# A change to a kernel

A Trainium2 kernel in raw Bass for eight cores. Each change is traced through the code before it is run; then its result is given, and at the end why.

## The inputs

From the reference program:

~~~python
D_MODEL = 1024
BATCH = 8
SEQ = 4096
DEPTH = 2
N_MIXERS = 2
D_FF = 2816
CONV_WIDTH = 31
ATTN_GROUPS = ((128, 1), (512, 4), (2048, 16))
N_GROUPS = len(ATTN_GROUPS)
HEADS_PER_GROUP = 8
HEAD_DIM = 128
QKV_COLS = N_GROUPS * 3 * HEADS_PER_GROUP * HEAD_DIM
ATTN_OUT = HEADS_PER_GROUP * HEAD_DIM
ATTN_BLOCK = 128
NORM_EPS = 1e-6
N_CONV_LAYERS = (DEPTH + N_MIXERS - 1) // N_MIXERS
N_ATTN_LAYERS = DEPTH // N_MIXERS
kernel_name = "hybrid_conformer_conv_dilated_attn_macaron"
def setup_inputs(seed: int = 0) -> dict:
    key = jax.random.key(seed)
    ks = jax.random.split(key, 16)
    nrm = lambda k, shape, scale: jax.random.normal(k, shape, jnp.float32) * scale
    return {
        "x": nrm(ks[0], (BATCH, SEQ, D_MODEL), 1.0),
        "norm_g": 1.0 + nrm(ks[1], (DEPTH, 3, D_MODEL), 0.02),
        "ffn_w_in": nrm(ks[2], (DEPTH, 2, D_MODEL, 2 * D_FF), D_MODEL ** -0.5),
        "ffn_w_out": nrm(ks[3], (DEPTH, 2, D_FF, D_MODEL), D_FF ** -0.5),
        "conv_w_pw1": nrm(ks[4], (N_CONV_LAYERS, D_MODEL, 2 * D_MODEL), D_MODEL ** -0.5),
        "conv_b_pw1": nrm(ks[5], (N_CONV_LAYERS, 2 * D_MODEL), 0.01),
        "conv_w_dw": nrm(ks[6], (N_CONV_LAYERS, CONV_WIDTH, D_MODEL), CONV_WIDTH ** -0.5),
        "conv_b_dw": nrm(ks[7], (N_CONV_LAYERS, D_MODEL), 0.01),
        "conv_norm_g": 1.0 + nrm(ks[8], (N_CONV_LAYERS, D_MODEL), 0.02),
        "conv_w_pw2": nrm(ks[9], (N_CONV_LAYERS, D_MODEL, D_MODEL), D_MODEL ** -0.5),
        "conv_b_pw2": nrm(ks[10], (N_CONV_LAYERS, D_MODEL), 0.01),
        "attn_w_qkv": nrm(ks[11], (N_ATTN_LAYERS, D_MODEL, QKV_COLS), D_MODEL ** -0.5),
        "attn_q_norm": 1.0 + nrm(ks[12], (N_ATTN_LAYERS, N_GROUPS, HEAD_DIM), 0.02),
        "attn_k_norm": 1.0 + nrm(ks[13], (N_ATTN_LAYERS, N_GROUPS, HEAD_DIM), 0.02),
        "attn_w_o": nrm(ks[14], (N_ATTN_LAYERS, ATTN_OUT, D_MODEL), ATTN_OUT ** -0.5),
    }
~~~

## The kernel

This version passes the check below. Parts that the changes do not touch are left out, as marked.

~~~python
import contextlib
import numpy as np
import concourse.bass as bass
import concourse.mybir as mybir
from concourse.bass_utils import run_bass_kernel_spmd
F32 = mybir.dt.float32
BF16 = mybir.dt.bfloat16
AF = mybir.ActivationFunctionType
ALU = mybir.AluOpType
P = 128
D = 1024
DC = 8
FF = 2816
FC = 22
T = 512
S = 4096
NT = S // T
NP = NT // 2
NHEAD = 8
# ... lines 20 to 22 left out
SH = 9
TW = SH * P
UH = 8
UW = UH + 256
# ... lines 27 to 38 left out
RING6 = (0, 1, 2, 3, 4, 5)
# ... lines 40 to 51 left out
class Kern:
# ... lines 53 to 59 left out
        self.at = {}
        self.sg_keys = []
        self.build()
    def sem(self, name):
        return self.nc.alloc_semaphore(name=name)
    def dram_in(self, name, shape, dt=F32):
        return self.nc.dram_tensor(name, list(shape), dt, kind="ExternalInput").ap()
# ... lines 67 to 134 left out
    def take(self, key, banks, frees=1):
        before = []
# ... lines 137 to 143 left out
        self.at[key] = (lead, self.nfull[lead], self.nfree[lead])
        return before
    def ring(self, ring, n=1):
        i = self.pos.get(ring, 0)
        self.pos[ring] = i + n
        return [ring[(i + j) % len(ring)] for j in range(n)]
    def full(self, key):
        b, f, r = self.at[key]
        return self.bank_full[b], f
    def free(self, key):
        b, f, r = self.at[key]
        return self.bank_free[b], r
    def bank(self, key):
        return self.ps[:, self.at[key][0], :]
    def claim(self, e, key, banks, frees=1):
        for k in self.take(key, banks, frees):
            e.wait_ge(*self.free(k))
        return self.ps[:, banks[0], :]
# ... lines 162 to 182 left out
    def slot_free(self, e, kind, k):
        r = RA if kind == "A" else RB
        if k >= r:
            e.wait_ge(*self.full(self.at[kind, k - r]))
# ... lines 187 to 195 left out
    def sp_fill(self, e, m):
        kind, k, idx = self.seq[m]
        r = RA if kind == "A" else RB
        if m < self.ncast:
            src = self.d_wa[idx] if kind == "A" else self.d_wb[idx]
            for i, c0, w in self.parts_of[m]:
                if i >= RS:
                    e.wait_ge(self.s_cast, i - RS + 1)
                e.dma_start(out=self.stage[i % RS][:, 0:w], in_=src[:, c0:c0 + w]).then_inc(self.s_st[i % RS], 16)
# ... lines 205 to 229 left out
    def sp_late_load(self, e, n):
# ... lines 231 to 238 left out
        src = self.d_wa[idx] if kind == "A" else self.d_wb[idx]
        e.dma_start(out=self.stage[i][:, 0:w], in_=src[:, c0:c0 + w]).then_inc(self.s_late_in[i], 16)
# ... lines 241 to 259 left out
    def build(self):
        nc = self.nc
        self.d_x = self.dram_in("x", [NT, P, DC * T])
        d_cols = self.dram_in("cols", [P, 144])
# ... lines 264 to 268 left out
        self.d_out = nc.dram_tensor("out", [NT, P, DC * T], F32, kind="ExternalOutput").ap()
        self.wA = nc.dram_tensor("wA", [NA, P, 2048], BF16).ap()
        self.wB = nc.dram_tensor("wB", [NB, P, FF], BF16).ap()
        self.xs = nc.dram_tensor("xs", [NT, P, DC * T], F32).ap()
        self.qk_s = nc.dram_tensor("qk_s", [3, NHEAD, 2, P, S], BF16).ap()
        self.v_s = nc.dram_tensor("v_s", [3, NHEAD, P, S], BF16).ap()
# ... lines 275 to 281 stand in the diff
        self.s_slot = {"A": [self.sem(f"slotA_loaded{i}") for i in range(RA)],
                       "B": [self.sem(f"slotB_loaded{i}") for i in range(RB)]}
        self.s_cst = {"A": [self.sem(f"cast_storedA{i}") for i in range(RA)],
                      "B": [self.sem(f"cast_storedB{i}") for i in range(RB)]}
# ... lines 286 to 300 left out
        self.s_xs = [self.sem(f"xs_stored{i}") for i in range(2)]
        self.s_tmade = self.sem("table_made")
        self.s_tst = [self.sem(f"table_stored{i}") for i in range(2)]
        self.s_dg = [self.sem(f"table_loaded{i}") for i in range(RD)]
# ... lines 305 to 313 stand in the diff
        self.s_zs = self.sem("conv_silu")
        self.s_v = [[self.sem(f"v_read{s}_{k}") for k in range(4)] for s in range(2)]
        self.s_sqh = self.sem("qk_square")
        self.s_r2 = self.sem("qk_rstd")
        self.s_qst = [self.sem(f"qk_stored{i}") for i in range(RQ)]
        self.s_vst = [self.sem(f"v_stored{i}") for i in range(2)]
        with contextlib.ExitStack() as top:
            sb = lambda name, shape, dt: top.enter_context(nc.sbuf_tensor(name, list(shape), dt))
            self.ps = top.enter_context(nc.psum_tensor("ps", [P, 8, 512], F32))
            self.ident_b = sb("ident_b", [P, P], BF16)
            self.onesd_b = sb("onesd_b", [P, P], BF16)
            self.ones_b = sb("ones_b", [P, P], BF16)
            self.cols = sb("cols_t", [P, 144], F32)
# ... lines 327 to 330 left out
            self.g32 = self.cols[:, 0:48].rearrange("p (d g) -> p d g", g=6)
            self.bcol = self.cols[:, 48:72].rearrange("p (d g) -> p d g", g=3)
            self.cvb = self.cols[:, 72:104]
            self.cvg = self.cols[:, 104:136]
            self.qkcol = self.cols[:, 136:142]
            with contextlib.ExitStack() as es:
                sb1 = lambda name, shape, dt: es.enter_context(nc.sbuf_tensor(name, list(shape), dt))
                self.setup(sb1("sqf", [P, 2 * P + 32], F32), d_cols, d_sq)
            with contextlib.ExitStack() as es:
                sbp = lambda name, shape, dt: es.enter_context(nc.sbuf_tensor("p1_" + name, list(shape), dt))
# ... lines 341 to 368 left out
    def setup(self, sqf, d_cols, d_sq):
        nc = self.nc
        def sp(e):
            e.dma_start(out=self.cols[:, :], in_=d_cols).then_inc(self.s_setup[0], 16)
            e.dma_start(out=sqf[:, :], in_=d_sq).then_inc(self.s_setup[1], 16)
        def pool(e):
            e.memset(self.ones_b[:, :], 1.0).then_inc(self.s_const, 1)
            e.memset(self.epsc[:, 0:1], float(D * EPS)).then_inc(self.s_const, 1)
# ... lines 377 to 379 left out
            e.tensor_copy(out=self.onesd_b[:, :], in_=sqf[:, P:2 * P]).then_inc(self.s_const, 1)
            e.tensor_copy(out=self.i32[:, :], in_=sqf[:, 2 * P:2 * P + 32]).then_inc(self.s_const, 1)
        def dve(e):
            e.wait_ge(self.s_setup[0], 16)
            e.tensor_scalar(out=self.cols[:, 0:48], in0=self.cols[:, 0:48], scalar1=float(np.sqrt(D)),
                            scalar2=None, op0=ALU.mult).then_inc(self.s_const, 1)
            e.tensor_scalar(out=self.cols[:, 104:136], in0=self.cols[:, 104:136], scalar1=float(np.sqrt(D)),
                            scalar2=None, op0=ALU.mult).then_inc(self.s_const, 1)
# ... lines 388 to 393 left out
    def alloc_common(self, sbp, ns):
        self.slotsA = sbp("slotsA", [P, RA * 2048], BF16)
        self.slotsB = sbp("slotsB", [P, RB * FF], BF16)
        self.xT = [sbp(f"xT{i}", [P, DC, T], F32) for i in range(ns)]
        self.sq = [[sbp(f"sq{s}{i}", [P, T], F32) for i in range(2)] for s in range(2)]
        self.acc = [sbp(f"acc{i}", [P, T], F32) for i in range(2)]
        self.accb = [sbp(f"accb{i}", [P, T], BF16) for i in range(2)]
        self.h = [sbp(f"h{i}", [P, DC, T], BF16) for i in range(2)]
        self.rstd = [sbp(f"rstd{i}", [P, T], F32) for i in range(2)]
        self.Gf = sbp("G", [P, 2 * FC * T], BF16)
        self.G = [self.Gf[:, i * FC * T:(i + 1) * FC * T].rearrange("p (j t) -> p j t", t=T) for i in range(2)]
        self.sg = [sbp(f"sg{i}", [P, T], F32) for i in range(3)]
    def alloc_phase1(self, sbp):
        self.stage = [sbp(f"stage{i}", [P, PART], F32) for i in range(RS)]
        self.late = [self.stage[3 + i][:, :].bitcast(BF16) for i in range(2)]
        self.U = sbp("U", [P, CG, UW], BF16)
        self.wcol = self.U[:, :, :].rearrange("p g m -> p (g m)")[:, 0:2 * CG * 36].bitcast(F32)
        own = sbp("tables", [P, 8 * TW], BF16)
        self.tab = [own[:, i * TW:(i + 1) * TW] for i in range(8)]
        self.tab += [self.Gf[:, 16384 + i * TW:16384 + (i + 1) * TW] for i in range(RD - 8)]
        self.h0 = [own[:, i * 4096:(i + 1) * 4096].rearrange("p (d t) -> p d t", t=T) for i in range(2)]
# ... lines 415 to 420 stand in the diff
        self.qst = [self.Gf[:, 9216 + i * 1024:9216 + (i + 1) * 1024] for i in range(RQ)]
        self.vst = [self.Gf[:, 13312 + i * 4096:13312 + (i + 1) * 4096] for i in range(2)]
    def act_square(self, e, s, n, dc, src):
        if dc == 0:
            if n:
                e.wait_ge(self.s_acc[s], 7 * n)
            e.activation(out=self.acc[s][:, :], in_=src, func=AF.Square).then_inc(self.s_sq[s], 1)
# ... lines 428 to 431 left out
        e.activation(out=self.sq[s][q % 2][:, :], in_=src, func=AF.Square).then_inc(self.s_sq[s], 1)
    def pool_sum(self, e, s, n, dc):
# ... lines 434 to 439 left out
        dst = self.acc[s]
        if dc == DC - 1:
            dst = self.accb[s]
            if n:
                e.wait_ge(*self.full(("ones", s, n - 1)))
        e.tensor_tensor(out=dst[:, :], in0=self.acc[s][:, :], in1=self.sq[s][q % 2][:, :], op=ALU.add).then_inc(self.s_acc[s], 1)
    def pe_ones(self, e, s, n, ring):
        key = ("ones", s, n)
        o = self.claim(e, key, self.ring(ring))
        e.wait_ge(self.s_acc[s], 7 * (n + 1))
        e.matmul(o, self.ones_b[:, :], self.accb[s][:, :], start=True, stop=True).then_inc(self.full(key)[0], 1)
# ... lines 451 to 455 left out
    def act_rstd(self, e, s, n):
        key = ("ones", s, n)
# ... lines 458 to 462 left out
        e.activation(out=r[:, :], in_=self.bank(key), func=AF.Ln, bias=self.epsc[:, 0:1]).then_inc(self.free(key)[0], 1)
        e.wait_ge(*self.free(key))
        e.activation(out=r[:, :], in_=r[:, :], func=AF.Exp, scale=-0.5).then_inc(self.s_rstd[s], 1)
    def dve_h(self, e, s, n, dc, xT, gi):
        if dc == 0:
            e.wait_ge(self.s_rstd[s], n + 1)
        e.scalar_tensor_tensor(out=self.h[s][:, dc, :], in0=xT[:, dc, :], scalar=self.g32[:, dc, gi:gi + 1],
                               in1=self.rstd[s][:, :], op0=ALU.mult, op1=ALU.mult).then_inc(self.s_h[s], 1)
# ... lines 471 to 502 left out
    def pe_in_set(self, e, p, st, s, js, k0, n):
        units = []
        for j in js:
            self.ready(e, "A", k0 + j)
            for half in (0, 1):
                key = ("i", p, st, s, j, half)
                units.append((key, self.blk(k0 + j), half))
                if n is None:
                    o = self.claim(e, key, self.ring(RING6))
                    for dc in range(DC):
                        ins = e.matmul(o, units[-1][1][:, dc, half * 128:(half + 1) * 128], self.h[s][:, dc, :],
                                       start=(dc == 0), stop=(dc == DC - 1))
                    ins.then_inc(self.full(key)[0], 1)
# ... lines 516 to 519 left out
        for dc in range(DC):
            e.wait_ge(self.s_h[s], 8 * n + dc + 1)
            for key, w, half in units:
                if dc == 0:
                    self.claim(e, key, self.ring(RING6))
                ins = e.matmul(self.bank(key), w[:, dc, half * 128:(half + 1) * 128], self.h[s][:, dc, :],
                               start=(dc == 0), stop=(dc == DC - 1))
                if dc == DC - 1:
                    ins.then_inc(self.full(key)[0], 1)
            if dc == 2 and s == 0 and (st != "F0" or p == 0):
                self.pe_ones(e, 1, n, Y2)
    def pe_out(self, e, p, st):
        k0 = self.b0(p, st)
        for gi in range(4):
            for s in (0, 1):
                for dc in (2 * gi, 2 * gi + 1):
# ... lines 536 to 538 left out
                    o = self.claim(e, key, self.ring(Y2))
                    for j in range(FC):
                        if dc == 0:
                            e.wait_ge(*self.free(("i", p, st, s, j, 1)))
                        ins = e.matmul(o, w[:, j, :], self.G[s][:, j, :], start=(j == 0), stop=(j == FC - 1))
                        if (gi, s, dc, j) == (3, 1, 6, 13) and st != "F3":
                            self.pe_ones(e, 0, self.ev(p, st), RING6)
                    ins.then_inc(self.full(key)[0], 1)
            for dc in (2 * gi, 2 * gi + 1):
                self.at["B", k0 + dc] = ("y", p, st, 1, dc)
    def pe_conv(self, e, p):
        for g in range(CG):
            m = p * CG + g
# ... lines 552 to 562 stand in the diff
                ins = e.matmul(o, w[:, sh * P:(sh + 1) * P], self.U[:, g, UH - sh:UH - sh + 256], start=(sh == 0), stop=(sh == SH - 1))
            if g % 2 == 1:
# ... lines 565 to 573 stand in the diff
    def dcount(self, p, g):
        per = len(range(g % RD, CG, RD))
        return p * per + g // RD + 1
    def pe_co(self, e, p):
        k0 = self.b0(p, "CO")
        wv = lambda dc: self.slot("B", k0 + dc // 2)[:, 0:2048].rearrange("p (q a c) -> p q a c", q=2, c=128)[:, dc % 2]
        for b in range(4):
# ... lines 581 to 587 stand in the diff
                    self.claim(e, key, self.ring(RING6))
                ins = e.matmul(self.bank(key), wv(dc)[:, c, :], self.h[0][:, c, :], start=(c == 0), stop=(c == DC - 1))
                if c == DC - 1:
                    ins.then_inc(self.full(key)[0], 1)
        for s, dcs in ((0, (6, 7)), (1, range(DC))):
            for dc in dcs:
                key = ("c", p, s, dc)
# ... lines 595 to 601 stand in the diff
                    self.pe_ones(e, 0, self.ev(p, "CO"), RING6)
        for b in range(4):
            self.at["B", k0 + b] = ("c", p, 1, 2 * b + 1)
    def pe_qk_mm(self, e, p, u, s, banks):
# ... lines 606 to 610 left out
        for dc in range(DC):
# ... lines 612 to 615 left out
            ins = e.matmul(self.ps[:, banks[s], :], w[:, dc, which * 128:(which + 1) * 128], h[s][:, dc, :],
                           start=(dc == 0), stop=(dc == DC - 1))
        if s == 1:
            ins.then_inc(self.full(("q1", p, u))[0], 1)
    def pe_qk_ones(self, e, p, u):
        key = ("q2", p, u)
        v = p * NU + u
        banks = self.ring(Y2, 2)
        self.claim(e, key, banks)
        e.wait_ge(self.s_sqh, v + 1)
        for s in (0, 1):
            ins = e.matmul(self.ps[:, banks[s], :], self.ones_b[:, :], self.sqh[v % 3][:, s * T:(s + 1) * T], start=True, stop=True)
        ins.then_inc(self.full(key)[0], 1)
    def pe_qk(self, e, p):
        k0 = self.a0(p, "Q")
        lead = []
        self.pos[RING6] = 0
# ... lines 633 to 658 left out
    def pe_v(self, e, p):
        k0 = self.a0(p, "V")
        for d in range(6):
# ... lines 662 to 667 left out
            for s in (0, 1):
                for b in range(4):
                    key = ("v", p, d, s, b)
                    o = self.claim(e, key, self.ring(RING6))
                    for dc in range(DC):
                        ins = e.matmul(o, h[s][:, dc, b * 128:(b + 1) * 128], w[:, dc], start=(dc == 0), stop=(dc == DC - 1))
                    ins.then_inc(self.full(key)[0], 1)
# ... lines 675 to 677 left out
    def act_p1(self, e):
        self.sgi = {k: i for i, k in enumerate(self.sg_keys)}
        self.after_setup(e)
        for s in range(2):
            for i, (a, b) in enumerate(((0, 2), (2, 8))):
                e.dma_start(out=self.xT[s][:, a:b, :].rearrange("p a t -> p (a t)"),
                            in_=self.d_x[s][:, a * T:b * T]).then_inc(self.s_x0[s][i], 16)
# ... lines 685 to 713 left out
    def act_in(self, e, p, st):
# ... lines 715 to 717 left out
        for s, j in self.units(st):
# ... lines 719 to 724 left out
            if st == "CI":
                e.activation(out=self.sg[v % 3][:, :], in_=self.bank(b), func=AF.Sigmoid,
                             bias=self.bcol[:, j, 1:2]).then_inc(self.free(b)[0], 1)
                if s == 1 and j >= 1:
                    self.act_u_store(e, p, j - 1)
                if s == 1 and j >= 2:
                    self.act_U(e, p, j - 2)
            else:
                e.activation(out=self.sg[v % 3][:, :], in_=self.bank(b), func=AF.Silu).then_inc(self.free(b)[0], 1)
# ... lines 734 to 747 stand in the diff
    def act_out(self, e, p, st):
        n = self.ev(p, st)
        for gi in range(4):
            for s in (0, 1):
                for dc in (2 * gi, 2 * gi + 1):
                    if (s, dc) == (1, 6):
                        self.act_rstd(e, 0, n)
                    e.wait_ge(*self.free(("y", p, st, s, dc)))
# ... lines 756 to 775 stand in the diff
        if p:
            e.wait_ge(self.s_zn, 8 * p)
        e.activation(out=self.zr[:, :], in_=self.bank(key)[:, 0:256], func=AF.Ln, bias=self.epsc[:, 0:1]).then_inc(self.free(key)[0], 1)
        e.wait_ge(*self.free(key))
        e.activation(out=self.zr[:, :], in_=self.zr[:, :], func=AF.Exp, scale=-0.5).then_inc(self.s_zr, 1)
        self.act_warm(e, AF.Silu)
        for m in range(8):
# ... lines 783 to 785 left out
            e.wait_ge(self.s_ust[i], self.ust_count(p, m + 8))
            e.activation(out=self.ust[i][:, :].rearrange("p (g m) -> p g m", g=8),
# ... lines 788 to 799 left out
    def act_qk(self, e, p):
        self.act_rstd(e, 1, self.ev_in(p, "Q"))
        for u in range(NU + 1):
            if u < NU:
                key = ("q1", p, u)
                v = p * NU + u
                b = self.at[key][0]
# ... lines 807 to 809 left out
                e.activation(out=self.sqh[v % 3].rearrange("p (s t) -> p s t", s=2), in_=self.ps[:, b:b + 2, :],
                             func=AF.Square).then_inc(self.s_sqh, 1)
            if 0 <= u - 1 < NU:
# ... lines 813 to 819 left out
                e.activation(out=r.rearrange("p (s t) -> p s t", s=2), in_=self.ps[:, b:b + 2, :], func=AF.Ln,
                             bias=self.epsc[:, 1:2]).then_inc(self.free(key)[0], 1)
                e.wait_ge(*self.free(key))
                e.activation(out=r, in_=r, func=AF.Exp, scale=-0.5).then_inc(self.s_r2, 1)
    def sp_qk_store(self, e, p, u):
# ... lines 825 to 828 left out
        dst = self.qk_s[g, hh, which]
        if g == 0:
            e.dma_start(out=dst[:, p * 1024:(p + 1) * 1024], in_=self.qst[v % RQ]).then_inc(self.s_qst[v % RQ], 16)
# ... lines 832 to 845 left out
    def act_v_store(self, e, p, d):
        g, half = QG[d // 2], d % 2
        src = self.vst[d % 2]
        e.wait_ge(*self.free(("v", p, d, 1, 3)))
        if g == 2:
            for hh in range(4):
                e.dma_start(out=self.v2_s[half * 4 + hh, p * 256:(p + 1) * 256].rearrange("(s m) c -> m s c", s=2),
                            in_=src[:, hh * 1024:(hh + 1) * 1024].rearrange("m (s c) -> m s c", s=2)).then_inc(self.s_vst[d % 2], 16)
        else:
            e.dma_start(out=self.v_s[g, half * 4:half * 4 + 4, :, p * 1024:(p + 1) * 1024].rearrange("h m c -> m h c"),
                        in_=src.rearrange("m (h c) -> m h c", h=4)).then_inc(self.s_vst[d % 2], 16)
    def vst_count(self, p, d):
        per = 2 * 16 + 64
        before = {0: 0, 1: 0, 2: 16, 3: 16, 4: 80, 5: 80}[d]
# ... lines 860 to 877 left out
    def dve_in(self, e, p, st, gi=None):
# ... lines 879 to 884 left out
        for s, j in self.units(st):
# ... lines 886 to 888 left out
            e.tensor_tensor(out=self.G[s][:, j, :], in0=self.bank(u), in1=self.sg[self.sgi[u] % 3][:, :],
                            op=ALU.mult).then_inc(self.free(u)[0], 1)
# ... lines 891 to 897 left out
    def dve_out(self, e, p, st, gi):
        n = self.ev(p, st) if gi is not None else None
        for g2 in range(4):
            for s in (0, 1):
                for dc in (2 * g2, 2 * g2 + 1):
# ... lines 903 to 905 left out
                    e.scalar_tensor_tensor(out=x[:, dc, :], in0=self.bank(key), scalar=0.5, in1=x[:, dc, :],
                                           op0=ALU.mult, op1=ALU.add).then_inc(self.free(key)[0], 1)
# ... lines 908 to 913 left out
    def dve_ci(self, e, p):
# ... lines 915 to 917 left out
        for s, c in self.units("CI"):
# ... lines 919 to 921 left out
            i = c % 4
            if s == 0 and (p or c >= 4):
                e.wait_ge(self.s_ust[i], self.ust_count(p, c))
            e.scalar_tensor_tensor(out=self.ust[i][:, :].rearrange("p (q s m) -> p s q m", q=4, s=2)[:, s],
                                   in0=self.bank(a).rearrange("p (q m) -> p q m", q=4), scalar=self.bcol[:, c, 0:1],
                                   in1=self.sg[self.sgi[g] % 3][:, :].rearrange("p (q m) -> p q m", q=4),
                                   op0=ALU.add, op1=ALU.mult).then_inc(self.free(a)[0], 1)
    def dve_conv(self, e, p):
# ... lines 930 to 954 stand in the diff
            for dc in range(DC):
                key = ("c", p, s, dc)
                e.wait_ge(*self.full(key))
                e.scalar_tensor_tensor(out=self.xT[s][:, dc, :], in0=self.bank(key), scalar=self.bcol[:, dc, 2:3],
                                       in1=self.xT[s][:, dc, :], op0=ALU.add, op1=ALU.add).then_inc(self.free(key)[0], 1)
# ... lines 960 to 962 left out
    def dve_qk(self, e, p):
# ... lines 964 to 966 left out
        for u in range(NU):
# ... lines 968 to 971 left out
            b = self.at[key][0]
# ... lines 973 to 976 left out
            for s in (0, 1):
# ... lines 978 to 982 left out
                e.scalar_tensor_tensor(out=out, in0=self.ps[:, b + s, :].rearrange("p (q m) -> p q m", q=4),
                                       scalar=self.qkcol[:, col:col + 1],
                                       in1=self.r2[v % 3][:, s * T:(s + 1) * T].rearrange("p (q m) -> p q m", q=4),
                                       op0=ALU.mult, op1=ALU.mult).then_inc(self.free(key)[0], 1)
    def dve_v(self, e, p):
        for d in range(6):
            if p or d >= 2:
                e.wait_ge(self.s_vst[d % 2], self.vst_count(p, d))
            for s in (0, 1):
                for b in range(4):
# ... lines 993 to 995 left out
                    e.tensor_copy(out=self.vst[d % 2].rearrange("p (h c) -> p h c", h=4)[:, :, o:o + 128],
                                  in_=self.bank(key).rearrange("p (h c) -> p h c", h=4)).then_inc(self.free(key)[0], 1)
# ... lines 998 to 1026 left out
    def pool_in(self, e, p, st):
        if st == "CI":
            if p:
                e.wait_ge(*self.full(("cv", p - 1, 15)))
                e.tensor_copy(out=self.U[:, :, 0:UH], in_=self.U[:, :, 256:UW]).then_inc(self.s_halo, 1)
            else:
                e.wait_ge(self.s_tmade, CG)
                e.memset(self.U[:, :, 0:UH], 0.0).then_inc(self.s_halo, 1)
# ... lines 1035 to 1042 left out
    def pool_table(self, e, g):
# ... lines 1044 to 1047 left out
        e.tensor_tensor(out=self.tab[g % 2].rearrange("p (x c) -> p x c", c=32),
                        in0=self.i32[:, :].unsqueeze(1).to_broadcast([P, 36, 32]),
                        in1=self.wcol[:, g * 36:(g + 1) * 36].unsqueeze(2).to_broadcast([P, 36, 32]),
                        op=ALU.mult).then_inc(self.s_tmade, 1)
    def pool_out(self, e, p, st):
        first = self.place["B", self.b0(p, st)]
        for gi in range(4):
            for s in (0, 1):
                for dc in (2 * gi, 2 * gi + 1):
                    self.pool_sum(e, s, self.ev(p, st), dc)
# ... lines 1058 to 1070 stand in the diff
            e.tensor_tensor(out=dst[:, :], in0=self.sg[2][:, :], in1=self.sg[c % 2][:, :], op=ALU.add).then_inc(self.s_zacc, 1)
    def pool_co(self, e, p):
        for s in (0, 1):
            for dc in range(DC):
# ... lines 1075 to 1087 left out
    def pool_v(self, e, p):
        first = self.place["A", self.a0(p, "V")]
        for d in range(6):
            self.pool_casts(e, self.reach(first + 2 * d))
            if d in (1, 2) and p + 1 < NP:
                for dc in range(DC):
                    self.pool_sum(e, d - 1, self.ev(p + 1, "X"), dc)
    def sp_p1(self, e):
        self.after_setup(e)
        e.dma_start(out=self.wcol, in_=self.d_wcol).then_inc(self.s_wcol, 16)
        for p in range(NP):
            self.late_n = 0
            at = lambda st: self.place["A", self.a0(p, st)]
# ... lines 1101 to 1130 left out
        for s in (0, 1):
            e.wait_ge(self.s_xs[s], 16 * NP)
# ... lines 1133 to 1150 left out
    def sp_table(self, e, p, g):
        i = g % RD
        if g >= RD:
            e.wait_ge(*self.full(("cv", p, (g - RD) // 2)))
        elif i >= 8:
            e.wait_ge(*self.full(("y", p, "F0", 1, DC - 1)))
        elif p:
# ... lines 1158 to 1161 left out
    def vo_store(self, e, p, m, q):
        s, k = divmod(m, 4)
        e.dma_start(out=self.vo_d[2 * p + s][:, 8 * k:8 * k + 8, q, :],
                    in_=self.ust[m % 4][q * 32:(q + 1) * 32, :].rearrange("r (g m) -> r g m", g=8)).then_inc(self.s_ust[m % 4], 16)
    def sp_vo_store(self, e, p, m):
        e.wait_ge(self.s_zs, 8 * p + m + 1)
        for q in (0, 1):
            self.vo_store(e, p, m, q)
# ... lines 1170 to 1179 stand in the diff
        self.qb = [[sbp(f"q{g}{i}", [P, S], BF16) for i in range(2)] for g in range(3)]
        self.kb = [[sbp(f"k{g}{i}", [P, S], BF16) for i in range(2)] for g in range(3)]
        self.vb = [[sbp(f"v{g}{i}", [P, S], BF16) for i in range(2)] for g in range(3)]
        self.Pt = [sbp(f"Pt{i}", [P, 1024], BF16) for i in range(4)]
        self.og = sbp("og", [P, S], F32)
        self.lg = sbp("lg", [P, S], F32)
        self.lt = [sbp(f"lt{i}", [P, T], F32) for i in range(2)]
        self.ot = [sbp(f"ot{i}", [P, T], F32) for i in range(2)]
        self.aost = [sbp(f"aost{i}", [P, T], BF16) for i in range(4)]
# ... lines 1189 to 1258 left out
    def pe_scores(self, e, un):
# ... lines 1260 to 1266 left out
        key = ("s", un)
        banks = self.ring(S4, 2)
        self.claim(e, key, banks)
        if g == 2:
            for t in (0, 1):
# ... lines 1272 to 1276 left out
                ins = e.matmul(o[:, 0:384], self.ident_b[:, :], self.mask[:, 4, 0:384], start=False, stop=True)
        else:
            for kk, qc, kp, kc, vp, vc in self.blocks(un):
# ... lines 1280 to 1283 left out
                if kk % 2 == 1:
                    m = 2 * g + (1 if x == 0 and (g == 1 or kk == 1) else 0)
                    ins = e.matmul(self.ps[:, banks[kk // 2], :], self.ident_b[:, :], self.mask[:, m, :], start=False, stop=True)
        ins.then_inc(self.full(key)[0], 1)
    def pe_pv(self, e, un, n):
# ... lines 1289 to 1301 left out
        if g == 2:
            pv = pt[:, 0:768].rearrange("p (t c) -> p t c", t=2)
            for t in (0, 1):
                vo = lambda b: v[:, ((b * 4 + 2 * a2 + t) * 4 + x) * 128:((b * 4 + 2 * a2 + t) * 4 + x + 1) * 128]
                e.matmul(o[:, t * 256:t * 256 + 256], vo(0), pv[:, t, 0:256], start=(t == 0), stop=False)
                ins = e.matmul(o[:, t * 256 + 128:t * 256 + 256], vo(1), pv[:, t, 256:384], start=False, stop=(t == 1))
            ins.then_inc(self.full(ko)[0], 1)
# ... lines 1309 to 1319 left out
        for kk, qc, kp, kc, vp, vc in self.blocks(un):
            e.matmul(ov[:, kk], v[:, vp * 128:(vp + 1) * 128], pv[:, kk, 0], start=(g == 0 and kk == 0), stop=False)
            ins = e.matmul(ov[:, kk], v[:, vc * 128:(vc + 1) * 128], pv[:, kk, 1], start=False, stop=(g == 1 and kk == 3))
        if g == 1:
            ins.then_inc(self.full(ko)[0], 1)
        for w in (0, 1):
# ... lines 1326 to 1328 left out
            ins = e.matmul(l, self.ones_b[:, :], rhs, start=(g == 0 and w == 0), stop=(g == 1 and w == 1))
        if g == 1:
            ins.then_inc(self.full(kl)[0], 1)
# ... lines 1332 to 1369 left out
    def dve_p2(self, e):
        e.wait_ge(self.s_maskb, 19)
        n = 0
        for hh in range(NHEAD):
            for x in range(4):
                for a2 in (0, 1):
# ... lines 1376 to 1383 left out
                    e.tensor_copy(out=self.og[:, c:c + 512], in_=self.bank(("o", un))).then_inc(self.free(("o", un))[0], 1)
                    e.wait_ge(*self.full(("l", un)))
                    e.tensor_copy(out=self.lg[:, c:c + 512], in_=self.bank(("l", un))).then_inc(self.free(("l", un))[0], 1)
# ... lines 1387 to 1390 left out
            for i in range(NT):
# ... lines 1392 to 1397 left out
                e.tensor_tensor(out=view(self.lt[n % 2][:, :]), in0=view(self.bank(kl)), in1=kept(self.lg), op=ALU.add).then_inc(self.free(kl)[0], 1)
# ... lines 1399 to 1401 left out
                e.tensor_tensor(out=view(self.ot[n % 2][:, :]), in0=view(self.bank(ko)), in1=kept(self.og), op=ALU.add).then_inc(self.free(ko)[0], 1)
# ... lines 1403 to 1408 left out
    def dve_fin(self, e, n):
# ... lines 1410 to 1413 left out
        e.tensor_tensor(out=self.aost[n % 4][:, :], in0=self.ot[n % 2][:, :], in1=self.lt[n % 2][:, :], op=ALU.mult).then_inc(self.s_ao, 1)
# ... lines 1415 to 1428 left out
    def sp_p3(self, e):
# ... lines 1430 to 1437 left out
        for i in range(4):
            e.wait_ge(self.s_out[i], 64 * NP // 2)
# ... lines 1440 to 1445 left out
    def pe_wo(self, e, p):
        k0 = self.b0(p, "WO")
        for s in (0, 1):
            for dc in range(DC):
# ... lines 1450 to 1455 left out
                for hh in range(NHEAD):
                    ins = e.matmul(o, w[:, hh, :], self.aot[s][:, hh, :], start=(hh == 0), stop=(hh == NHEAD - 1))
                ins.then_inc(self.full(key)[0], 1)
# ... lines 1459 to 1480 left out
    def dve_p3(self, e):
        for p in range(NP):
            n = self.ev(p, "WO")
            for s in (0, 1):
                i = 2 * p + s
                e.wait_ge(self.s_x3[i % 4], 16 * (p // 2 + 1))
                for dc in range(DC):
# ... lines 1488 to 1490 left out
                    e.tensor_tensor(out=x, in0=self.bank(key), in1=x, op=ALU.add).then_inc(self.free(key)[0], 1)
# ... lines 1492 to 1496 left out
    def pool_p3(self, e):
        for p in range(NP):
# ... lines 1499 to 1502 left out
def make_in_maps(inputs):
    f = lambda a: np.ascontiguousarray(np.asarray(a, dtype=np.float32))
    win = f(inputs["ffn_w_in"]).reshape(4, D, 2 * FF)
    wout = f(inputs["ffn_w_out"]).reshape(4, FF, D)
    pw1, pw2 = f(inputs["conv_w_pw1"]).reshape(D, 2 * D), f(inputs["conv_w_pw2"]).reshape(D, D)
    qkv, wo = f(inputs["attn_w_qkv"]).reshape(D, 9216), f(inputs["attn_w_o"]).reshape(D, D)
    def two(w, ca, cb):
        return np.concatenate([w[:, ca:ca + 128], w[:, cb:cb + 128]], axis=1).reshape(DC, P, 256).transpose(1, 0, 2).reshape(P, 2048)
    wa = np.zeros((NA, P, 2048), np.float32)
# ... lines 1512 to 1517 stand in the diff
        for hh in range(8):
            wa[96 + 8 * g + hh] = two(qkv, g * 3072 + hh * 128, g * 3072 + 1024 + hh * 128)
        for j in range(4):
            c0 = g * 3072 + 2048 + j * 256
            wa[120 + 4 * g + j] = two(qkv, c0, c0 + 128)
    wb = np.zeros((NB, P, FF), np.float32)
    for li in range(4):
        for dc in range(8):
            wb[li * 8 + dc] = wout[li][:, dc * 128:(dc + 1) * 128].reshape(FC, P, 128).transpose(1, 0, 2).reshape(P, FF)
    for w, i0 in ((pw2, 32), (wo, 36)):
        for b in range(4):
            wb[i0 + b, :, 0:2048] = w[:, b * 256:(b + 1) * 256].reshape(DC, P, 2, 128).transpose(1, 2, 0, 3).reshape(P, 2048)
    chunk = lambda v: v.reshape(DC, P).T
    by32 = lambda v: np.tile(v.reshape(CG, 32).T, (4, 1))
    b1 = f(inputs["conv_b_pw1"]).reshape(2, D)
# ... lines 1533 to 1539 stand in the diff
    cols[:, 139:142] = f(inputs["attn_k_norm"]).reshape(3, 128).T
    wd = f(inputs["conv_w_dw"]).reshape(CW, CG, 32)
    wcol = np.zeros((4, 32, CG, 36), np.float32)
    for q in range(4):
        for x in range(36):
            lag = x - q
            if 0 <= lag <= CW - 1:
                wcol[q, :, :, x] = wd[CW - 1 - lag].T
    r = np.arange(P)
    sq = np.zeros((P, 2 * P + 32), np.float32)
    sq[:, 0:P] = np.eye(P, dtype=np.float32)
    sq[:, P:2 * P] = (r[:, None] // 32 == r[None, :] // 32)
    sq[:, 2 * P:] = (r[:, None] % 32 == np.arange(32)[None, :])
    tau = 4 * (r % 32) + r // 32
    pieces = []
    for t in (tau, r):
        pieces.append(np.where(t[:, None] >= t[None, :], 0.0, NEG))
        pieces.append(np.where(t[None, :] >= t[:, None], 0.0, NEG))
    pieces.append(np.full((P, P), NEG))
    masks = np.concatenate(pieces, axis=1)
    shared = {"cols": cols, "squares": sq, "masks": f(masks),
              "wcol": f(wcol.reshape(P, CG * 36)), "wa": wa, "wb": wb}
    x = f(inputs["x"])
    maps = []
    for c in range(8):
        m = dict(shared)
        m["x"] = f(x[c].reshape(NT, P, 4, DC, P).transpose(0, 4, 3, 2, 1).reshape(NT, P, DC * T))
        maps.append(m)
    return maps
def unpermute(out):
    return np.ascontiguousarray(out.reshape(NT, P, DC, 4, P).transpose(0, 4, 3, 2, 1).reshape(S, D))
# ... lines 1571 to 1577 left out
~~~

## The check

Each version is built for the chip and then run in the instruction-level simulator with its race detector on. The run must end, and the outputs must be finite and agree with the reference within bounds. A version can fail by a data race, a semaphore race, a deadlock, NaN or inf, wrong values, a read of memory that it has not written, or a refusal by the build. The simulator fills memory that was never written with NaN and refuses most reads of bytes that still belong to an earlier tile. The race detector takes semaphore waits and drains, with what follows from them, as order. Queue order serves between TensorE's matmuls and transposes, except in the row-tile case below; on another engine it does not order a compute instruction's write after an earlier compute instruction's read, whatever the distance. It also counts as data races, when nothing orders them, two engines on one PSUM bank and 32-partition quadrant, reads included; two matmuls from different row tiles of one tiling mode into one bank and quadrant; and two Pool instructions in which different Q7 cores both read or both write the same 16 partitions, the cores being counted from each operand's start partition. A wait on an engine's compute instruction covers its earlier compute instructions. Most reads of SBUF or PSUM bytes last written under another tensor's name are refused, padding included.

## Change 1, to the kernel above

~~~diff
--- before.py
+++ after.py
@@ -275,7 +275,7 @@
         self.v2_s = nc.dram_tensor("v2_s", [NHEAD, S // 4, 512], BF16).ap()
         self.ao_s = nc.dram_tensor("ao_s", [NT, P, NHEAD, T], BF16).ap()
         self.dg_s = nc.dram_tensor("dg_s", [CG, P, TW], BF16).ap()
-        self.u_d = nc.dram_tensor("u_d", [NP, DC, P, 1024], BF16).ap()
+        self.u_d = nc.dram_tensor("u_d", [NP, DC, 4, P, 256], BF16).ap()
         self.vo_d = nc.dram_tensor("vo_d", [NT, CG, CG, 4, P], BF16).ap()
         self.bank_full = [self.sem(f"bank_full{i}") for i in range(8)]
         self.bank_free = [self.sem(f"bank_free{i}") for i in range(8)]
@@ -305,9 +305,7 @@
         self.s_ust = [self.sem(f"u_stored{i}") for i in range(4)]
         self.s_U = [self.sem(f"u_read{i}") for i in range(4)]
         self.s_halo = self.sem("halo_in_u")
-        self.s_zsq = self.sem("conv_squares")
         self.s_zacc = self.sem("conv_squares_added")
-        self.s_zg = self.sem("conv_weighted")
         self.s_zr = self.sem("conv_rstd")
         self.s_warm = self.sem("act_table_warmed")
         self.s_zn = self.sem("conv_normed")
@@ -415,6 +413,7 @@
         self.z = self.Gf[:, 0:16384].bitcast(F32).rearrange("p (g m) -> p g m", m=256)
         self.ust = [sbp(f"ust{i}", [P, 1024], BF16) for i in range(4)]
         self.zaccb = sbp("zaccb", [P, T], BF16)
+        self.zq = [self.accb[0], self.accb[1]]
         self.zr = sbp("zr", [P, 256], F32)
         self.r2 = [self.Gf[:, i * 2048:(i + 1) * 2048].bitcast(F32) for i in range(3)]
         self.sqh = [self.Gf[:, 6144 + i * 1024:6144 + (i + 1) * 1024] for i in range(3)]
@@ -552,11 +551,11 @@
             if g == 0:
                 e.wait_ge(self.s_halo, p + 1)
             if g % 8 == 0:
-                e.wait_ge(self.s_U[g // 8], 128 * (p + 1))
+                e.wait_ge(self.s_U[g // 8], 32 * (p + 1))
             e.wait_ge(self.s_dg[self.dslot(g)], 16 * self.dcount(p, g))
             key = ("cv", p, g // 2)
             if g % 2 == 0:
-                self.claim(e, key, self.ring(RING6))
+                self.claim(e, key, self.ring(RING6), 4)
             o = self.bank(key)[:, (g % 2) * 256:(g % 2) * 256 + 256]
             w = self.tab[self.dslot(g)]
             for sh in range(SH):
@@ -565,9 +564,12 @@
                 ins.then_inc(self.full(key)[0], 1)
         key = ("zones", p)
         o = self.claim(e, key, self.ring(Y2))[:, 0:256]
-        e.wait_ge(self.s_zacc, 15 * (p + 1))
-        for i in range(2):
-            ins = e.matmul(o, self.onesd_b[:, :], self.zaccb[:, i * 256:(i + 1) * 256], start=(i == 0), stop=(i == 1))
+        e.wait_ge(self.s_zacc, 13 * (p + 1))
+        for part, src in enumerate((self.zaccb, self.zq[0], self.zq[1])):
+            if part:
+                e.wait_ge(*self.free(("cv", p, 13 + part)))
+            for i in range(2):
+                ins = e.matmul(o, self.onesd_b[:, :], src[:, i * 256:(i + 1) * 256], start=(part + i == 0), stop=(part + i == 3))
         ins.then_inc(self.full(key)[0], 1)
     def dslot(self, g):
         return g % RD
@@ -581,7 +583,7 @@
             self.ready(e, "B", k0 + b)
         for c in range(DC):
             if c % 2 == 0:
-                e.wait_ge(self.s_v[0][c // 2], 64 * (p + 1))
+                e.wait_ge(self.s_v[0][c // 2], 32 * (p + 1))
             for dc in range(6):
                 key = ("c", p, 0, dc)
                 if c == 0:
@@ -595,7 +597,7 @@
                 o = self.claim(e, key, self.ring(Y2))
                 for c in range(DC):
                     if s == 1 and dc == 0 and c % 2 == 0:
-                        e.wait_ge(self.s_v[1][c // 2], 64 * (p + 1))
+                        e.wait_ge(self.s_v[1][c // 2], 32 * (p + 1))
                     ins = e.matmul(o, wv(dc)[:, c, :], self.h[s][:, c, :], start=(c == 0), stop=(c == DC - 1))
                 ins.then_inc(self.full(key)[0], 1)
                 if (s, dc) == (1, 1):
@@ -734,14 +736,14 @@
     def act_u_store(self, e, p, c):
         e.wait_ge(*self.free(("i", p, "CI", 1, c, 0)))
         e.wait_ge(*self.free(("i", p, "CI", 0, c, 0)))
-        e.dma_start(out=self.u_d[p, c], in_=self.ust[c % 4][:, :]).then_inc(self.s_ust[c % 4], 16)
+        e.dma_start(out=self.u_d[p, c].rearrange("q i m -> i q m"),
+                    in_=self.ust[c % 4][:, :].rearrange("i (q m) -> i q m", q=4)).then_inc(self.s_ust[c % 4], 16)
     def act_U(self, e, p, c):
         e.wait_ge(self.s_ust[c % 4], self.ust_count(p, c) + 16)
         if c == 0:
             e.wait_ge(self.s_halo, p + 1)
-        for q in range(4):
-            e.dma_start(out=self.U[q * 32:(q + 1) * 32, 4 * c:4 * c + 4, UH:UW],
-                        in_=self.u_d[p, c].rearrange("(j r) (q m) -> q r j m", r=32, q=4)[q]).then_inc(self.s_U[c // 2], 16)
+        e.dma_start(out=self.U[:, 4 * c:4 * c + 4, UH:UW],
+                    in_=self.u_d[p, c].rearrange("q (r j) m -> (q r) j m", j=4)).then_inc(self.s_U[c // 2], 16)
     def done_sg(self, v):
         key = self.sg_keys[v]
         return self.free(key if key[2] != "CI" else key[:5] + (0,))
@@ -756,20 +758,25 @@
                     self.act_square(e, s, n, dc, self.xT[s][:, dc, :])
     def act_conv(self, e, p):
         self.act_u_store(e, p, DC - 1)
-        self.act_U(e, p, DC - 2)
-        self.act_U(e, p, DC - 1)
         for c in range(16):
-            e.wait_ge(*self.free(("cv", p, c)))
+            key = ("cv", p, c)
+            e.wait_ge(*self.full(key))
             dst = self.sg[2]
-            if c:
-                q = 15 * p + c - 1
+            if c >= 14:
+                dst = self.zq[c - 14]
+            elif c:
+                q = 13 * p + c - 1
                 if q >= 2:
                     e.wait_ge(self.s_zacc, q - 1)
                 dst = self.sg[c % 2]
             elif p:
-                e.wait_ge(self.s_zacc, 15 * p)
-            e.activation(out=dst[:, :].rearrange("p (g m) -> p g m", g=2), in_=self.z[:, 2 * c:2 * c + 2, :],
-                         func=AF.Square).then_inc(self.s_zsq, 1)
+                e.wait_ge(self.s_zacc, 13 * p)
+            for i in (0, 1):
+                g = 2 * c + i
+                e.activation(out=dst[:, i * 256:(i + 1) * 256], in_=self.bank(key)[:, i * 256:(i + 1) * 256], func=AF.Square,
+                             bias=self.cvb[:, g:g + 1]).then_inc(self.free(key)[0], 1)
+            if c in (0, 1):
+                self.act_U(e, p, DC - 2 + c)
         key = ("zones", p)
         self.act_warm(e, AF.Ln)
         e.wait_ge(*self.full(key))
@@ -930,25 +937,20 @@
         for c in range(16):
             key = ("cv", p, c)
             e.wait_ge(*self.full(key))
-            e.tensor_tensor(out=self.z[:, 2 * c:2 * c + 2, :], in0=self.bank(key).rearrange("p (g m) -> p g m", g=2),
-                            in1=self.cvb[:, 2 * c:2 * c + 2].unsqueeze(2).to_broadcast([P, 2, 256]),
-                            op=ALU.add).then_inc(self.free(key)[0], 1)
-            if c >= 2:
-                self.dve_zg(e, p, c - 2)
-        self.dve_zg(e, p, 14)
-        self.dve_zg(e, p, 15)
+            for i in (0, 1):
+                g = 2 * c + i
+                e.scalar_tensor_tensor(out=self.z[:, g, :], in0=self.bank(key)[:, i * 256:(i + 1) * 256],
+                                       scalar=self.cvb[:, g:g + 1], in1=self.cvg[:, g:g + 1].to_broadcast([P, 256]),
+                                       op0=ALU.add, op1=ALU.mult).then_inc(self.free(key)[0], 1)
         e.wait_ge(self.s_zr, p + 1)
-        e.wait_ge(self.s_zg, 16 * (p + 1))
+        e.wait_ge(*self.free(("cv", p, 15)))
+        for c in range(10, 15):
+            e.wait_ge(*self.free(("cv", p, c)))
         for s in (0, 1):
             for k in range(4):
                 zz = self.z[:, 8 * k:8 * k + 8, s * 128:(s + 1) * 128]
                 e.tensor_tensor(out=zz, in0=zz, in1=self.zr[:, s * 128:(s + 1) * 128].unsqueeze(1).to_broadcast([P, 8, 128]),
                                 op=ALU.mult).then_inc(self.s_zn, 1)
-    def dve_zg(self, e, p, c):
-        zz = self.z[:, 2 * c:2 * c + 2, :]
-        e.wait_ge(self.s_zsq, 16 * p + c + 1)
-        e.tensor_tensor(out=zz, in0=zz, in1=self.cvg[:, 2 * c:2 * c + 2].unsqueeze(2).to_broadcast([P, 2, 256]),
-                        op=ALU.mult).then_inc(self.s_zg, 1)
     def dve_co(self, e, p):
         n = self.ev(p, "CO")
         for s in (0, 1):
@@ -1058,13 +1060,14 @@
             self.pool_casts(e, min(self.reach(first + 2 * gi + 2), first + (6, 8, 11, 14)[gi]))
     def pool_conv(self, e, p):
         self.pool_casts(e, self.reach(self.place["A", self.a0(p, "CI")] + 8))
-        for c in range(1, 16):
-            q = 15 * p + c - 1
-            e.wait_ge(self.s_zsq, 16 * p + c + 1)
+        e.wait_ge(*self.free(("cv", p, 0)))
+        for c in range(1, 14):
+            q = 13 * p + c - 1
+            e.wait_ge(*self.free(("cv", p, c)))
             if q:
                 e.wait_ge(self.s_zacc, q)
             dst = self.sg[2]
-            if c == 15:
+            if c == 13:
                 dst = self.zaccb
                 if p:
                     e.wait_ge(*self.full(("zones", p - 1)))
@@ -1170,10 +1173,9 @@
     def sp_vo_read(self, e, p, m):
         s, k = divmod(m, 4)
         e.wait_ge(self.s_ust[m % 4], self.ust_count(p, m + 8) + 64)
-        for j in range(4):
-            src = self.vo_d[2 * p + s].rearrange("r (c j) q m -> j r c (q m)", j=4)[j]
-            e.dma_start(out=self.h[s][j * 32:(j + 1) * 32, 2 * k:2 * k + 2, :],
-                        in_=src[:, 2 * k:2 * k + 2]).then_inc(self.s_v[s][k], 16)
+        for c in (2 * k, 2 * k + 1):
+            e.dma_start(out=self.h[s][:, c, :],
+                        in_=self.vo_d[2 * p + s].rearrange("r (c j) q m -> c r j (q m)", j=4)[c]).then_inc(self.s_v[s][k], 16)
     def ust_count(self, p, n):
         return p * 160 + (16 * (n // 4) if n < 8 else 32 + 64 * ((n - 8) // 4))
     def alloc_phase2(self, sbp):
@@ -1512,6 +1514,9 @@
     for li in range(4):
         for j in range(FC):
             wa[li * 22 + j] = two(win[li], j * 128, FF + j * 128)
+    mixed = lambda v: v.reshape(v.shape[:-1] + (DC, 4, 32)).swapaxes(-1, -2).reshape(v.shape)
+    pw1 = np.concatenate([mixed(pw1[:, :D]), mixed(pw1[:, D:])], axis=1)
+    pw2 = mixed(pw2.T).T
     for c in range(8):
         wa[88 + c] = two(pw1, c * 128, D + c * 128)
     for g in range(3):
@@ -1533,7 +1538,7 @@
     cols = np.zeros((P, 144), np.float32)
     ng = f(inputs["norm_g"]).reshape(6, D)
     cols[:, 0:48] = np.stack([chunk(ng[g]) for g in range(6)], axis=2).reshape(P, 48)
-    cols[:, 48:72] = np.stack([chunk(b1[0]), chunk(b1[1]), chunk(f(inputs["conv_b_pw2"]).reshape(D))], axis=2).reshape(P, 24)
+    cols[:, 48:72] = np.stack([chunk(mixed(b1[0])), chunk(mixed(b1[1])), chunk(f(inputs["conv_b_pw2"]).reshape(D))], axis=2).reshape(P, 24)
     cols[:, 72:104] = by32(f(inputs["conv_b_dw"]).reshape(D))
     cols[:, 104:136] = by32(f(inputs["conv_norm_g"]).reshape(D))
     cols[:, 136:139] = f(inputs["attn_q_norm"]).reshape(3, 128).T
~~~

### Trace

1. The diff, in order.
- `u_d` becomes `[NP, DC, 4, P, 256]`, the same byte count.
- Semaphores `s_zsq` and `s_zg` are removed.
- `zq` aliases `accb[0]` and `accb[1]`, each `[P, 512]` BF16.
- `pe_conv`: the `s_U` target goes 128 to 32, and the `cv` claim takes frees=4. The zones sum has six matmuls over `zaccb` and `zq`, waits 13 on `s_zacc`, then waits on free of cv 14 and 15.
- `pe_co`: the `s_v` targets go 64 to 32.
- `act_u_store` and `act_U`: new DMA layout, one DMA per c for U.
- `act_conv`: squares read the PSUM bank directly with bias `cvb`. `act_U` of c=6 and 7 moves inside the loop.
- `dve_conv`: two `scalar_tensor_tensor` per c, from PSUM into z. `dve_zg` is gone.
- `pool_conv`: adds for c=1..13, waiting on free of cv c.
- `sp_vo_read`: two DMAs per call instead of four.
- Host: `mixed` permutes the pw1 columns, the pw2 rows and b1.

2. Channel permutation. `mixed` reshapes to (8,4,32) and swaps, so new index r*4+j holds old j*32+r. `act_u_store` writes `u_d[p,c][q,i,m]` with i = r*4+j. `act_U` reads "q (r j) m -> (q r) j m", so U partition q*32+r, group 4c+j receives old channel 128c+32j+r. This is what the old read "(j r)" gave. q steps 128*256 elements and r steps 4*256 with count 32, so (q r) merges into one step. The biases `b1` are mixed alike. `h[:, c, :]` after `sp_vo_read` has partition r*4+j, and pw2's rows are mixed to match. The values agree.

3. DMA counts. `s_U[c // 2]` gets 16 for each of c=2k and 2k+1, hence 32 per pass, matching `32 * (p + 1)`. `s_v[s][k]` gets two increments of 16, hence 32, also matching.

4. Does the `sp_vo_read` shape hold? The destination is `[128, 512]` and the source is `[32, 4, 512]`, with steps r = 32*512 and j = 512, so r and j cannot merge. Element counts agree at 65536. Whether the builder insists on equal shapes is not shown, so this stays a residual risk and not a finding.

5. Semaphore arithmetic. `s_zacc` gets one increment for each of c=1..13, that is 13 per pass. The ACT index is q = 13p + c - 1. At p=0: c=1 has q=0, no wait; c=3 has q=2 and waits 1; c=13 has q=12 and waits 11. Pool's add for c waits `s_zacc >= q`, its previous add. At c=13 the result goes to `zaccb`, and PE waits 13. These are consistent.

6. Accumulation group of zones. part+i equals 0 only at (0,0), giving start; it equals 3 only at (2,1), giving stop. The three sources have two halves each. Legal.

7. Could moving `act_U` deadlock? `pe_conv` at g=24 (cv 12) needs `s_U[3]`, from c=6 and 7. ACT issues those after cv 0 and cv 1, which need only `s_U[0]`. Pool waits free of cv c, raised by ACT and DVE after full, and PE's claim of cv 6 waits free of cv 0. ACT at c=6 waits `s_zacc` 4, which needs Pool's c=4 add, which needs free of cv 4. No cycle appears.

8. Are `accb` bytes free for `zq`? The CI `ones` matmul reading `accb[s]` is finished before `act_rstd` runs, since that needs the bank full. The next Pool write of `accb` is the CO sum, after the CO matmuls and DVE adds, which follow zones in PE order. Each `zq` square is a bf16 write by ACT to SBUF, and PE waits free of cv 14 and 15 before reading. Closed by `e.wait_ge(*self.free(("cv", p, 13 + part)))`.

9. The removed chain. Before, DVE alone read the cv bank; `act_conv` began with `e.wait_ge(*self.free(("cv", p, c)))` and read `self.z` in SBUF. Now ACT has `e.wait_ge(*self.full(key))` followed by `in_=self.bank(key)[:, i * 256:(i + 1) * 256]`, while DVE has its own `e.wait_ge(*self.full(key))` followed by `in0=self.bank(key)[:, i * 256:(i + 1) * 256]`. Does anything order the two?

10. First trip, p=0, c=0. PE finishes g=1 and raises full of cv 0. ACT's wait and DVE's wait are met by that same increment. ACT runs two `Square` reads of the bank over all 128 partitions; DVE runs two `scalar_tensor_tensor` reads of the same bank and partitions. Both raise `free(key)`, but nobody waits on it between the two engines: the waiters are Pool (free of cv 0), PE's later claim, and DVE only after its loop. So all four quadrants of one bank are read by two engines unordered.

11. Middle trip, c=7. ACT waits `s_zacc` for q=6, value 5, meaning Pool's c=5 add is done. That bounds ACT behind DVE's c=5 reads, but says nothing of DVE's c=7 read. c=15 has no `s_zacc` wait at all. Both engines again start on full. Splitting by halves does not help, since both halves lie in one 2 KiB bank. The Trainium skill's PSUM page states that ScalarE-read against VectorE-read on one bank and quadrant raises `PSUM_COLLISION`, even on disjoint columns.

12. Remaining places. DVE's final multiply waits free of cv 10..15, covering its own z writes. `cvg` broadcast to `[P, 256]` is an SBUF second input, so only one input comes from PSUM, which is legal.

13. Weighing. The unordered ACT and DVE reads of one bank occur in the first convolution trip on every schedule, and a detector that works on ordering will report them. The DMA shape in step 4 is a lesser doubt about the build. The forecast is a data race in the form of a PSUM bank conflict at `act_conv` against `dve_conv`.

Verdict before the run: it fails with a data race (chance of passing: 4 in 100).

### Result

The version failed with a data race.

~~~text
PsumBankConflict: PSUM bank conflict (core 0): Activation READ(ps) and the earlier DVE READ(ps) both use PSUM bank 1, partitions 0-31, and nothing orders them: the earlier instruction is DVE instruction #112 and engine Activation is only synchronized with DVE instructions through #110.
Prior Instruction I-30390 : DVE TensorScalarPtr out=[dt.float32@p1_G_set+256:[[11264, 128], [1, 256]]] in=[dt.float32@ps_set+768:[[4096, 128], [1, 256]], dt.float32@cols_t_set+73:[[144, 128], [1, 1]], dt.float32@cols_t_set+105:[[144, 128], [0, 256]]] op0=AluOpType.add reverse0=False op1=AluOpType.mult reverse1=False apply_transpose=False is_tensor_scalar_addr=False is_scalar_tensor_tensor=True is_tensor_tensor_scan=False negate_second_output=False  update:S[bank_free1]++1
Current Instruction I-25237 : ACT Activation out=[dt.float32@p1_sg2_set:[[512, 128], [1, 256]]] in=[dt.float32@ps_set+512:[[4096, 128], [1, 256]], dt.float32@cols_t_set+72:[[144, 128], [1, 1]], 1, 0] func=ActivationFunctionType.Square  update:S[bank_free1]++1
~~~

## Trying a fix

Steps 9 and 10 found this. Bank 1 holds cv 0: Activation's ps+512 with bias cols 72 is its g=0 square, DVE #112's ps+768 with cols 73 and 105 its g=1 operation. Activation must wait for both DVE increments on bank_free1, two below the final count.

~~~diff
--- before.py
+++ after.py
@@ -761,5 +761,6 @@
         for c in range(16):
             key = ("cv", p, c)
-            e.wait_ge(*self.full(key))
+            freed, count = self.free(key)
+            e.wait_ge(freed, count - 2)
             dst = self.sg[2]
             if c >= 14:
~~~

The claim has waited for all earlier frees, so count - 2 can only be reached by DVE's two increments for this key; Activation's own two follow the wait. DVE waits for full, so the matmuls are ordered too. DVE's loop waits on nothing from Activation except bank reuse six trips back, so no cycle appears. The remaining risk is a fault hidden behind the first, in the new DMA layouts or the accb alias. Chance of passing: 85 in 100.

The patched version passed the check.

The run confirms that Activation's wait for DVE's two increments orders the reads in every `cv` bank; the patched version was not run on a chip. The patch cures the fault and gives up the overlap of both engines on one bank. The forecast's "waits on nothing from Activation except bank reuse" is false: cv 12's matmuls also need `s_U[3]`, from DMAs that Activation issues after its squares of cv 0 and cv 1.

## Why change 1 failed

The rule that decides the case stands in the check and on the Trainium skill's PSUM page: two engines may not access one bank and 32-partition quadrant unordered, reads included, disjoint columns too.

In the passing kernel before the change ACT waited on `free` and read `self.z` in SBUF, so only DVE read the bank. On trn2 the two reads do harm where they overlap: in the same page's measurements colliding readers mostly got wrong data.

The trace in hindsight. The trace's forecast of a data race was right. Steps 9 and 10 decided it and hold.

The counts in steps 5, 7 and 11 recount correctly. What step 11 says of c=15, that it has no `s_zacc` wait at all, holds also for c=14. Step 7 asks whether the moved `act_U` calls could close a cycle; the patched version, in which ACT also waits for DVE before each square, ran to the end.

Step 4's doubt about the DMA shape is settled for this check's build: the failing version was built and run, and the patched version keeps those lines. Step 8's account of the CO order rests partly on left-out lines; the patched version passed with the `accb` alias in place.

To carry over. When a change makes a second engine read a PSUM bank directly, check that a wait, directly or through other engines, orders its accesses against the other engine's to the same bank and 32-partition quadrant; a shared wait on the matmul's count does not order the two, even for two reads.
